# A change to a kernel

A Trainium2 kernel in Tile. Each change is traced through the code before it is run; then its result is given, and at the end why.

## The inputs

From the reference program:

~~~python
D_MODEL = 2048
BATCH = 1
SEQ = 256
DEPTH = 1
N_HEADS = 16
HEAD_DIM = D_MODEL // N_HEADS
N_KV_GROUPS = 4
CMP_BLOCK = 32
CMP_STRIDE = 16
SLC_BLOCK = 64
N_SELECT = 16
WINDOW = 512
Q_BLOCK = 64
PHI_HIDDEN = HEAD_DIM
FORCE_BONUS = 1.0e4
ROPE_THETA = 10000.0
CONV_DIM = D_MODEL
CONV_WIDTH = 3
D_INNER = D_MODEL
SSD_HEAD_DIM = 64
SSD_HEADS = D_INNER // SSD_HEAD_DIM
SSD_GROUPS = 4
SSD_STATE = 128
SSD_CONV = 4
SSD_CHUNK = 128
D_FF = 4 * D_MODEL
PLE_DIM = 256
N_BRANCHES = 3
EPS = 1e-6
KV_DIM = N_KV_GROUPS * HEAD_DIM
SSD_XBC = D_INNER + 2 * SSD_GROUPS * SSD_STATE
PROJ_WIDTHS = (N_HEADS * HEAD_DIM, KV_DIM, KV_DIM, KV_DIM, KV_DIM, KV_DIM, KV_DIM, N_HEADS * 3,
               CONV_DIM, CONV_DIM, CONV_DIM, D_INNER, SSD_XBC, SSD_HEADS, N_BRANCHES * D_MODEL)
PROJ_TOTAL = sum(PROJ_WIDTHS)
kernel_name = 'hybrid_nsa_shortconv_ssd_block'
~~~

The reference program's inputs, by name, type and shape:

~~~text
x: float32 [1, 256, 2048]
p: float32 [1, 1, 256, 256]
positions: int32 [1, 256]
g_mix: float32 [1, 2048]
w_in: float32 [1, 2048, 22608]
nsa_pe_k: float32 [1, 32, 128]
nsa_pe_v: float32 [1, 32, 128]
phi_k_w1: float32 [1, 4096, 128]
phi_k_b1: float32 [1, 128]
phi_k_w2: float32 [1, 128, 128]
phi_k_b2: float32 [1, 128]
phi_v_w1: float32 [1, 4096, 128]
phi_v_b1: float32 [1, 128]
phi_v_w2: float32 [1, 128, 128]
phi_v_b2: float32 [1, 128]
sconv_w: float32 [1, 3, 2048]
ssd_conv_w: float32 [1, 4, 3072]
ssd_conv_b: float32 [1, 3072]
ssd_dt_bias: float32 [1, 32]
ssd_a_log: float32 [1, 32]
ssd_d: float32 [1, 32]
ssd_norm_g: float32 [1, 2048]
w_o: float32 [1, 2048, 2048]
g_mlp: float32 [1, 2048]
w_up: float32 [1, 2048, 8192]
w_down: float32 [1, 8192, 2048]
g_ple: float32 [1, 2048]
w_ple: float32 [1, 256, 2048]
w_ple_gate: float32 [1, 2048, 2048]
g_final: float32 [2048]
~~~

## The kernel

This version passes the check below. Parts that the changes do not touch are left out, as marked.

~~~python
import numpy as np
import concourse.bacc as _bacc
import concourse.bass as bass
import concourse.tile as _tile
from concourse import mybir
from concourse.bass_utils import run_bass_kernel_spmd
F32 = mybir.dt.float32
R32 = mybir.dt.float32r
I32 = mybir.dt.int32
AF = mybir.ActivationFunctionType
OP = mybir.AluOpType
AX = mybir.AxisListType
D = 2048
T = 256
FF = 8192
EPS = 1e-6
NEG = -1.0e30
SCALE = 128 ** -0.5
C_Q, C_KC, C_VC, C_KS, C_VS, C_KW, C_VW = 0, 2048, 2560, 3072, 3584, 4096, 4608
C_GN, C_CB, C_CC, C_CU, C_Z, C_X = 5120, 5168, 7216, 9264, 11312, 13360
C_B, C_C, C_DT, C_GM = 15408, 15920, 16432, 16464
INV_FREQ = [
# ... lines 23 to 31 left out
TURN = [0.1591796875, -2.4750828742980957e-05, 6.421032594516873e-09,
        -3.943512183468556e-13, 7.35089072945172e-17]
NB4, NT, WIDTH, BUDGET, WARM, XB, LAG, NRAW, LAG2, NW = 10, 12, 4, 1200.0, 14, 1, 2, 6, 2, 4
def _units():
    u = [("kc", 0, C_KC), ("ks", 0, C_KS), ("vs", 0, C_VS), ("kw", 0, C_KW), ("vw", 0, C_VW),
         ("vc", 0, C_VC), ("small", 0, 0), ("B", 0, C_B), ("C", 0, C_C)]
    for j in range(4):
        o = 512 * j
        u += [("g0", j, C_GM + o), ("q", j, C_Q + o), ("x", j, C_X + o), ("z", j, C_Z + o),
              ("g2", j, C_GM + 4096 + o), ("cc", j, C_CC + o), ("cu", j, C_CU + o),
              ("cb", j, C_CB + o), ("g1", j, C_GM + 2048 + o)]
    return u
def _pieces(name):
    if name in ("vc", "g0"):
        return [256] * 8
    return [128] * 2 if name == "small" else [256, 256, 128] * 4 if name in ("B", "C") else [512] * 8
class Stream:
    def __init__(self, nc, tc, pool, specs, depth):
        self.nc, self.tc, self.pool, self.specs, self.depth = nc, tc, pool, specs, depth
        self.raw, self.parts, self.nl, self.nv = {}, {}, 0, 0
    def load(self, upto):
        while self.nl <= min(upto, len(self.specs) - 1):
            r = self.pool.tile([128, 1024], F32, tag="raw", name="raw", bufs=self.depth)
            self.nc.sync.dma_start(r, self.specs[self.nl][0])
            self.raw[self.nl] = r
            self.nl += 1
    def convert(self, upto):
        nc = self.nc
        while self.nv <= min(upto, len(self.specs) - 1):
            n = self.specs[self.nv][1]
            self.load(self.nv + self.depth - 1)
            s = self.raw.pop(self.nv)
            w = self.pool.tile([128, 2, 1024], R32, tag="w", name="w", bufs=NW)
            with self.tc.high_priority(offset=2000):
                nc.scalar.activation(w[:, 0], s, AF.Copy)
                nc.vector.tensor_tensor(w[:, 1], s, w[:, 0].bitcast(F32), OP.subtract)
            self.parts[self.nv] = w.rearrange("p a (k n) -> p a k n", n=n)
            self.nv += 1
    def get(self, i):
        self.convert(i + 1)
        return self.parts.pop(i)
class Side:
    def __init__(self, width):
        self.jobs, self.credit, self.width, self.done = [], 0.0, width, set()
    def push(self, g, name=None, needs=()):
        self.jobs.append((g, name, needs))
    def _step(self, job):
        g, name, needs = job
        if not self.done.issuperset(needs):
            return None
        try:
            return next(g)
        except StopIteration:
            self.jobs.remove(job)
            self.done.add(name)
            return 0
    def run(self, ns):
        self.credit = min(self.credit + ns, 2 * ns)
        for job in self.jobs[:self.width]:
            if self.credit <= 0:
                break
            self.credit -= self._step(job) or 0
    def finish(self, *names):
        while any(not names or n in names for _, n, _ in self.jobs):
            for job in self.jobs[:self.width]:
                self._step(job)
def _kern(tc, xT, xn, pT, pos, wbig, consts, colp, rowp, w2p, normg, gfin, cw, scwr, out):
    nc = tc.nc
    V, S, PE, G = nc.vector, nc.scalar, nc.tensor, nc.gpsimd
    from contextlib import ExitStack
    es = ExitStack()
    pool = lambda name, **k: es.enter_context(tc.tile_pool(name=name, **k))
    cst = pool("cst", bufs=1)
    sb = pool("sb", bufs=1)
    psum = pool("psum", bufs=4, space=bass.MemoryType.PSUM)
    dram = pool("dram", bufs=1, space=bass.MemoryType.DRAM)
    def b4(shape, dt=F32, name="b4"):
        return sb.tile(shape, dt, tag="b4", name=name, bufs=NB4)
    def tt(shape, dt=F32, name="t"):
        return sb.tile(shape, dt, tag="t", name=name, bufs=NT)
    def kv(shape, dt=F32, name="kv"):
        return sb.tile(shape, dt, tag="kv", name=name, bufs=9)
    def sm(shape, dt=F32, name="sm"):
        return sb.tile(shape, dt, tag="sm", name=name, bufs=16)
    def acc(shape=(128, 512)):
        return psum.tile(list(shape), F32, tag="acc", name="acc", bufs=4)
    def halves(tag):
        return [psum.tile([128, 2, T], F32, tag=tag, name="half", bufs=4) for _ in range(4)]
    def ps(shape=(128, 512)):
        return psum.tile(list(shape), F32, tag="s", name="s", bufs=4)
    def split(h, lo, src, scale=None):
        if scale is None:
            S.activation(h, src, AF.Copy)
            V.tensor_tensor(lo, src, h.bitcast(F32), OP.subtract)
        else:
            S.activation(h, src, AF.Copy, scale=scale)
            V.scalar_tensor_tensor(lo, src, scale, h.bitcast(F32), op0=OP.mult, op1=OP.subtract)
    def mm3(o, a, b, start, stop):
        (ah, al), (bh, bl) = a, b
        PE.matmul(o, ah, bh, start=start, stop=False)
        PE.matmul(o, ah, bl, start=False, stop=False)
        PE.matmul(o, al, bh, start=False, stop=stop)
    def bc(ap, shape):
        return ap.to_broadcast(list(shape))
    def rowbc(t, off, n):
        return bass.AP(tensor=t.tensor, offset=t.offset + off, ap=[[0, 128], [1, n]])
    def sl(i, n=128):
        return slice(n * i, n * i + n)
    units = _units()
    npiece = wbig.shape[0]
    widths = [w for name, _, _ in units for w in _pieces(name)]
    widths += [512] * (npiece - len(widths))
    ws = Stream(nc, tc, sb, [(wbig[i], widths[i]) for i in range(npiece)], NRAW)
    side = Side(WIDTH)
    cur = [0]
    def both():
        cur[0] += 1
        return ws.get(cur[0] - 1)
    def piece():
        w = both()
        return w[:, 0], w[:, 1]
    zero = tt([128, 512], name="zero")
    V.memset(zero, 0.0)
    zr = tt([128, 512], R32, name="zr")
    S.activation(zr, zero, AF.Copy)
    wu = ps()
    for i in range(WARM):
        PE.matmul(wu, zr[:, 0:128], zr, start=True, stop=True)
    kb = cst.tile([128, 512], F32, name="kb")
    col = cst.tile([128, 155], F32, name="col")
    row = cst.tile([128, 224], F32, name="row")
    posi = cst.tile([128, 2], I32, name="posi")
    xw = tt([128, 2, 128], name="w2raw")
    nc.sync.dma_start(col, colp)
    xr, xb = [], []
    for c in range(4):
        r = b4([128, 4, T], name="xr")
        for h in range(2 if c == 0 else 1):
            q = slice(2 * h, 2 * h + 2) if c == 0 else slice(0, 4)
            nc.sync.dma_start(r[:, q], xT[:, 4 * c + q.start:4 * c + q.stop, :])
            if c == 0:
                ws.load(h)
        xr.append(r)
        if c == 1:
            ws.load(3)
        if c == 2:
            ws.load(4)
        if c == 1:
            nc.sync.dma_start(posi, pos)
            nc.sync.dma_start(kb, consts)
        if c == 2:
            nc.sync.dma_start(row, rowbc(rowp, 0, 224))
            nc.sync.dma_start(xw, w2p)
    def load_xb(c):
        n = len(xb)
        if n < 4 and (n or c >= XB):
            xb.append(kv([128, 2, 512], name="xb"))
            nc.sync.dma_start(xb[n], xn[:, :, sl(n, 512)])
    ident, cbias, tri = kb[:, 0:128], kb[:, 128:256], kb[:, 256:384]
    cmpb = kb[:, 384:416].rearrange("p (m n) -> p m n", m=2)
    cmpm = kb[:, 416:448].rearrange("p (m n) -> p m n", m=2)
    inv = kb[:, 448:512]
    g_mix, g_mlp, g_ple = col[:, 0:16], col[:, 16:32], col[:, 32:48]
    pe_k, pe_v = col[:, 48:80], col[:, 80:112]
    b1k, b1v, b2k = col[:, 112:113], col[:, 113:114], col[:, 114:115]
    cwb = col[:, 115:155].rearrange("p (s a) -> p s a", a=5)
    dtb, alog, dsk, b2v = row[:, 0:32], row[:, 32:64], row[:, 64:96], row[:, 96:224]
    def aT(name):
        return sb.tile([128, 4, 2, T], R32, tag="aT", name=name, bufs=4)
    def part(a, i, kk, q):
        return a[i][:, kk, q] if isinstance(a, tuple) else a[:, kk, i, q]
    hT = []
    for c in range(4):
        a = aT("hT")
        h, lo = a[:, :, 0], a[:, :, 1]
        for k in range(4):
            split(h[:, k], lo[:, k], xr[c][:, k], scale=g_mix[:, 4 * c + k:4 * c + k + 1])
            if c == 0 and k % 2:
                ws.convert(k // 2)
        hT.append(a)
    def rsqrt(dst, ss, n, count):
        v = sm([128, n], name="v")
        V.tensor_scalar(v, ss, 1.0 / count, EPS, op0=OP.mult, op1=OP.add)
        i = sm([128, n], I32, name="i")
        V.tensor_scalar(i, v.bitcast(I32), 1, None, op0=OP.logical_shift_right)
        y = sm([128, n], name="y")
        V.tensor_scalar(y.bitcast(I32), i, -1.0, float(0x5F3759DF), op0=OP.mult, op1=OP.add)
        a = sm([128, n], name="a")
        for k in range(3):
            V.scalar_tensor_tensor(a, y, -0.5, y, op0=OP.mult, op1=OP.mult)
            V.tensor_tensor(a, a, v, OP.mult)
            V.scalar_tensor_tensor(dst if k == 2 else y, a, 1.5, y, op0=OP.add, op1=OP.mult)
    def sumsq(parts, src, m, i):
        scr = tt([128, 512], name="scr")
        S.activation(scr, src, AF.Square, accum_out=parts[:, m, i:i + 1])
    rs = cst.tile([128, 2], F32, name="rs")
    ssp = cst.tile([128, 2, 4], F32, name="ssp")
    trir = cst.tile([128, 128], R32, name="trir")
    cosT = cst.tile([128, 2, 64], F32, name="cosT")
    sinT = cst.tile([128, 2, 2, 64], F32, name="sinT")
    posf = cst.tile([128, 2], F32, name="posf")
    expa = cst.tile([128, 32], F32, name="expa")
    def rstd_job():
        for n in range(4):
            while len(xb) <= n:
                yield None
            for m in range(2):
                sumsq(ssp, xb[n][:, m], m, n)
            yield 600
        ss = cst.tile([128, 2], F32, name="ss")
        V.tensor_reduce(ss, ssp, axis=AX.X, op=OP.add)
        rsqrt(rs, ss, 2, D)
        yield 1000
    def lag(n=0):
        for _ in range(LAG + n):
            yield None
    def rope_tables():
        V.tensor_copy(posf, posi)
        ang = tt([128, 128], name="ang")
        for m in range(2):
            V.tensor_scalar(ang[:, sl(m, 64)], inv, posf[:, m:m + 1], None, op0=OP.mult)
        ah = tt([128, 128], R32, name="ah")
        al = tt([128, 128], name="al")
        S.activation(ah, ang, AF.Copy)
        V.tensor_tensor(al, ang, ah.bitcast(F32), OP.subtract)
        yield 600
        terms = [(1, 3), (0, 4), (1, 2), (0, 3), (1, 1), (0, 2), (1, 0), (0, 1), (0, 0)]
        s = tt([128, 128], name="s")
        def frac(dst, src):
            i = tt([128, 128], I32, name="i")
            f = tt([128, 128], name="f")
            V.tensor_copy(i, src)
            V.tensor_copy(f, i)
            V.tensor_tensor(dst, src, f, OP.subtract)
        for n, (a, d) in enumerate(terms):
            p = tt([128, 128], name="p")
# ... lines 268 to 282 left out
        V.tensor_scalar(c, c, -1.0, 0.25, op0=OP.mult, op1=OP.add)
        tp = 2.0 * float(np.pi)
        S.activation(sinT[:, :, 1], s2, AF.Sin, scale=tp)
        S.activation(sinT[:, :, 0], s2, AF.Sin, scale=-tp)
        S.activation(cosT, c.rearrange("p (m i) -> p m i", m=2), AF.Sin, scale=tp)
        S.activation(expa, alog, AF.Exp)
        S.activation(trir, tri, AF.Copy)
        yield 1500
    scr, scu = {}, {}
    for j in range(4):
        scr[j] = dram.tile([259, 512], F32, name="scrx%d" % j)
        G.dma_start(scr[j][0:3, :], zero[0:3, :])
        scu[j] = dram.tile([258, 512], F32, name="scru%d" % j)
        G.dma_start(scu[j][0:2, :], zero[0:2, :])
    acsd = dram.tile([32, 2, 128], F32, name="acsd")
    kT = [kv([128, 2, 528], R32, name="kT") for _ in range(4)]
    vv = {(b, m): kv([128, 2, 512], R32, name="vv") for b in range(2) for m in range(2)}
    K_AT = {(0, 1): 0, (0, 0): 128, (1, 0): 272, (1, 1): 400}
    vcg = cst.tile([128, 4, 128], R32, name="vcg")
    pc = cst.tile([128, 2, 4, 3, 32], F32, name="pc")
    cbm = cst.tile([128, 2, 4, 128], F32, name="cbm")
    ct1 = cst.tile([128, 2, 512], R32, name="ct1")
    b0 = cst.tile([128, 2, 512], R32, name="b0")
    gt = cst.tile([128, 2, 48], F32, name="gt")
    dtt = cst.tile([128, 2, 32], F32, name="dtt")
    acs = cst.tile([128, 2, 32], F32, name="acs")
    ea = cst.tile([128, 2, 32], F32, name="ea")
    G.memset(pc, 0.0)
    w2h = cst.tile([128, 2, 128], R32, name="w2h")
    w2l = cst.tile([128, 2, 128], R32, name="w2l")
    hN = []
    def norm_job():
        ones = tt([128, 128], R32, name="ones")
        S.activation(ones, ident, AF.Copy, scale=0.0, bias=1.0)
        dg = tt([128, 2, 128], name="dg")
        for m in range(2):
            V.tensor_scalar(dg[:, m], ident, rs[:, m:m + 1], None, op0=OP.mult)
        dh, dl = tt([128, 256], R32, name="dh"), tt([128, 256], R32, name="dl")
        split(dh, dl, dg.rearrange("p m t -> p (m t)"))
        yield 900
        yield from lag()
        p = ps([128, 256])
        PE.matmul(p, ones, dh, start=True, stop=False)
        PE.matmul(p, ones, dl, start=False, stop=True)
        rb = tt([128, 256], name="rb")
        S.activation(rb, p, AF.Copy)
        yield 300
        for c in range(4):
# ... lines 331 to 334 left out
    def renorm():
        for c in range(4):
            a = aT("hN")
            split(a[:, :, 0], a[:, :, 1], xr[c])
            hN.append(a)
    def rope(dst, src, m):
        t = tt([128, 4, 2, 64], name="rt")
        V.tensor_tensor(dst, src, bc(cosT[:, m, None, None, :], [128, 4, 2, 64]), OP.mult)
        for h in range(2):
            V.tensor_tensor(t[:, :, h], src[:, :, 1 - h], bc(sinT[:, m, h, None, :], [128, 4, 64]), OP.mult)
        V.tensor_tensor(dst, dst, t, OP.add)
    def rview(ap):
        return ap.rearrange("p (h a i) -> p h a i", h=4, a=2)
    def transpose4(src):
        p = ps()
        for g in range(4):
            PE.transpose(p[:, sl(g)], src[:, sl(g)], ident)
        return p
    cT = {}
    def k_job(ev, br):
        if br == 2:
            cT[0] = b4([128, 4, T], name="cT")
        rr = []
        for m in range(2):
# ... lines 359 to 363 left out
        for m in range(2):
# ... lines 365 to 367 left out
            else:
                o = K_AT[br, m]
                for g in range(4):
                    split(kT[g][:, 0, o:o + 128], kT[g][:, 1, o:o + 128], p[:, sl(g)])
            yield 900
    def conv_x(j, dst):
        steps = [(hf, m) for hf in range(2) for m in range(2)]
        taps, src = {}, {}
        def load(n):
            hf, m = steps[n]
            if m == 0:
                w, bias = b4([128, 4, 256], name="cw"), tt([128, 256], name="cbias")
                off = (2 * j + hf) * 1280
                G.dma_start(w, rowbc(cw, off, 1024).rearrange("p (a c) -> p a c", a=4))
                G.dma_start(bias, rowbc(cw, off + 1024, 256))
                taps[hf] = w, bias
            src[n] = b4([128, 4, 256], name="cv")
            s = scr[j]
            nc.sync.dma_start(src[n], bass.AP(tensor=s.tensor, offset=s.offset + 128 * m * 512 + 256 * hf,
                                              ap=[[512, 128], [512, 4], [1, 256]]))
# ... lines 388 to 403 left out
    def conv_t(dst, accs, w):
        for s in range(4):
            u, d = accs[:, s], dst[:, s]
            V.tensor_scalar(d, u, w[:, s, 3:4], w[:, s, 4:5], op0=OP.mult, op1=OP.add)
            for i in range(1, 4):
                V.scalar_tensor_tensor(d[:, i:], u[:, :T - i], w[:, s, 3 - i:4 - i], d[:, i:],
                                       op0=OP.mult, op1=OP.add)
# ... lines 411 to 437 left out
    def dt_job(ev):
# ... lines 439 to 447 left out
        n = [128, 64]
        a, e, z, z2, s = (sm(n, name=q) for q in ("a", "e", "z", "z2", "s"))
        V.scalar_tensor_tensor(a, x, -1.0, x, op0=OP.mult, op1=OP.max)
        S.activation(e, a, AF.Exp, scale=-1.0)
        V.tensor_scalar(z, e, 2.0, None, op0=OP.add)
        V.reciprocal(z, z)
# ... lines 454 to 458 left out
        V.scalar_tensor_tensor(s, s, 1.0, z, op0=OP.add, op1=OP.mult)
        V.tensor_scalar(a, x, 0.0, None, op0=OP.max)
        V.scalar_tensor_tensor(f(dtt), s, 2.0, a, op0=OP.mult, op1=OP.add)
        da = sm([128, 2, 32], name="da")
        V.scalar_tensor_tensor(da, dtt, -1.0, bc(expa[:, None, :], [128, 2, 32]), op0=OP.mult, op1=OP.mult)
        dh, dl = sm([128, 64], R32, name="dh"), sm([128, 64], R32, name="dl")
        split(dh, dl, f(da))
        yield 3000
        yield from lag(LAG2)
        p = ps()
        PE.matmul(p[:, 0:64], trir, dh, start=True, stop=False)
        PE.matmul(p[:, 0:64], trir, dl, start=False, stop=True)
        V.tensor_copy(f(acs), p[:, 0:64])
        S.activation(ea, acs, AF.Exp)
        yield 300
        yield from lag(LAG2)
        p = ps()
        o = tt([128, 2, 128], name="acsT")
        for m in range(2):
            PE.transpose(p[0:32, sl(m)], acs[:, m], ident)
        V.tensor_copy(o[0:32], p[0:32, 0:256].rearrange("p (m l) -> p m l", m=2))
        G.dma_start(acsd, o[0:32])
        yield 300
    blk = {}
    def blk_job(which):
        pe = (pe_k, pe_v)[which]
        v = cT[which].rearrange("p g (n s) -> p g n s", s=16)
        for c in range(4):
            a, sh = (v[:, :, 0:15], 8 * c) if c < 2 else (v[:, :, 1:16], 8 * c - 16)
            b = tt([128, 8, 60], name="blk")
            for g in range(4):
                V.tensor_tensor(b[:, :, sl(g, 15)].rearrange("p j n -> p n j"), a[:, g, :, sh:sh + 8],
                                bc(pe[:, None, sl(c, 8)], [128, 15, 8]), OP.add)
            s = b4([128, 8, 2, 64], R32, name="blks")
            G.memset(s.bitcast(F32), 0.0)
            split(s[:, :, 0, 0:60], s[:, :, 1, 0:60], b)
            blk[which, c] = s
            yield 1500
    hp = {}
    def phi_piece(which, c):
        w = both()
        if c == 0:
            hp[which] = ps([128, 2, 128])
        s = blk.pop((which, c))
        for k in range(8):
            st = s[:, k].rearrange("p a n -> p (a n)")
            PE.matmul(hp[which], st, w[:, :, k], start=c == 0 and k == 0, stop=c == 3 and k == 7)
    def phi_job(which):
        q = tt([128, 2, 128], name="hq")
        S.activation(q, hp.pop(which), AF.Copy)
        yield 300
        yield from lag(LAG2)
        p = ps([128, 2, 2, 64])
        for i in range(2):
            PE.transpose(p[:, i].rearrange("p a n -> p (a n)"), q[:, i], ident)
        s = tt([128, 64], name="hs")
        V.tensor_reduce(s, p.rearrange("p a b n -> p n (a b)"), axis=AX.X, op=OP.add)
        h = tt([128, 4, 15], name="hid")
        S.activation(h, s[:, 0:60].rearrange("p (g n) -> p g n", g=4), AF.Silu, bias=(b1k, b1v)[which])
        if which == 0:
            hh, hl = tt([128, 60], R32, name="hh"), tt([128, 60], R32, name="hl")
            split(hh, hl, h.rearrange("p g n -> p (g n)"))
            yield 600
            yield from lag(LAG2)
            p = ps([128, 60])
            mm3(p, (w2h[:, 0], w2l[:, 0]), (hh, hl), True, True)
            k = tt([128, 4, 15], name="kcmp")
            S.activation(k, p.rearrange("p (g n) -> p g n", g=4), AF.Identity, bias=b2k)
            for g in range(4):
                split(kT[g][:, 0, 256:271], kT[g][:, 1, 256:271], k[:, g])
            yield 700
        else:
            hv = b4([128, 2, 4, 4, 32], R32, name="hv")
            G.memset(hv.bitcast(F32), 0.0)
            for r in range(4):
                split(hv[:, 0, :, r, 0:15], hv[:, 1, :, r, 0:15], h)
            yield 1000
            yield from lag(LAG2)
            p = ps()
            for g in range(4):
                st = [hv[:, i, g].rearrange("p r n -> p (r n)") for i in range(2)]
                mm3(p[:, sl(g)], st, (w2h[:, 1], w2l[:, 1]), True, True)
            vc = tt([128, 4, 128], name="vc")
            V.tensor_tensor(vc, p.rearrange("p (g d) -> p g d", g=4), bc(b2v[:, None, :], [128, 4, 128]), OP.add)
            S.activation(vcg, vc, AF.Copy)
            V.tensor_tensor(vcg[64:96], vc[64:96], vcg[64:96].bitcast(F32), OP.subtract)
            yield 1300
    sig0, sig1, sig2, zs, cbe, mg, have = {}, {}, {}, {}, {}, {}, {}
    def merge(j, dst, a, b):
        m = tuple(sorted(dst))
        o = mg[j][:, :, 128 * m[0]:128 * m[-1] + 128]
        new = [x for x in m if x not in have[j]]
        assert len(new) in (0, len(m))
        have[j].update(m)
        if new and b is None:
            V.tensor_copy(o, a)
        elif new:
            V.tensor_tensor(o, a, b, OP.mult)
        elif b is None:
            V.tensor_tensor(o, o, a, OP.add)
        else:
            for s in range(2):
                t = tt([128, 2, 128 * len(m)], name="mt")
                V.tensor_tensor(t, a[:, 2 * s:2 * s + 2], b[:, 2 * s:2 * s + 2], OP.mult)
                V.tensor_tensor(o[:, 2 * s:2 * s + 2], o[:, 2 * s:2 * s + 2], t, OP.add)
    def merged(j):
        if j not in mg:
            mg[j] = kv([128, 4, T], name="mg")
            have[j] = set()
    def attn_job(j, ev):
# ... lines 569 to 574 left out
        yield from lag()
        for m in range(2):
            p = transpose4(rr[m])
            qh, ql = tt([128, 4, 128], R32, name="qh"), tt([128, 4, 128], R32, name="ql")
            split(qh, ql, p.rearrange("p (h t) -> p h t", h=4))
            qq.append((qh, ql))
            yield 600
        yield from lag()
        k0, k1 = kT[j][:, 0], kT[j][:, 1]
        gates = [gt[:, m, 12 * j:12 * j + 12].rearrange("p (h b) -> p h b", b=3) for m in range(2)]
        cs, pt, ot, npv = {}, {}, {}, {}
        def pv(m, v, p):
            if m not in ot:
                ot[m] = ps()
                npv[m] = 0
            n = npv[m]
            npv[m] += 1
            first, last = n == 0, n == (2 if m == 0 else 4)
            if isinstance(v, tuple):
                mm3(ot[m], v, p, first, last)
            else:
                PE.matmul(ot[m], v, p, start=first, stop=last)
        def scores(m, kind, hs):
            qh, ql = qq[m]
            lo, n = {"b": (128, 272), "s": (0, 272), "w": (272, 256)}[kind]
            p = ps()
            for i, h in enumerate(hs):
                mm3(p[:, n * i:n * i + n], (qh[:, h], ql[:, h]), (k0[:, lo:lo + n], k1[:, lo:lo + n]), True, True)
            return p
        def softmax(m, kind, hs, p, e):
            nr, nk = e.shape[1], e.shape[2]
            mx, su, cf = sm([128, 2], name="mx"), sm([128, 2], name="su"), sm([128, 2], name="cf")
            g = gates[m][:, hs[0]:hs[0] + len(hs), :]
            if kind == "b":
                v = p[:, 0:288].rearrange("p (a k) -> p a k", k=144)[:, :, 0:128]
                d, gg = v, g[:, 0, 1:3]
            elif kind == "s":
                v = p[:, None, 0:256]
                d, gg = v[:, :, 0:128], g[:, 0, 1:2]
            else:
                v = p.rearrange("p (a k) -> p a k", k=256)
                d, gg = v[:, :, 128:256], g[:, :, 2]
            V.tensor_tensor(d, d, bc(cbias[:, None, :], [128, nr, 128]), OP.add)
            if kind != "w":
                c = 128 if kind == "b" else 256
                V.tensor_tensor(cs[m][:, hs[0]], p[:, c:c + 16], cmpb[:, m], OP.add)
            V.tensor_reduce(mx[:, :nr], v, axis=AX.X, op=OP.max)
            V.tensor_scalar(mx[:, :nr], mx[:, :nr], -SCALE, None, op0=OP.mult)
            for r in range(nr):
                S.activation(e[:, r], v[:, r], AF.Exp, bias=mx[:, r:r + 1], scale=SCALE, accum_out=su[:, r:r + 1])
            V.reciprocal(cf[:, :nr], su[:, :nr])
            V.tensor_tensor(cf[:, :nr], cf[:, :nr], gg, OP.mult)
            V.tensor_tensor(e, e, bc(cf[:, :nr, None], [128, nr, nk]), OP.mult)
        def spread(m, kind, u, p):
            if (m, kind) not in pt:
                pt[m, kind] = (b4([128, 2, 4, 128], R32, name="pth"), b4([128, 2, 4, 128], R32, name="ptl"))
            h, lo = (x[:, :, 2 * u:2 * u + 2].rearrange("p a h t -> p h a t") for x in pt[m, kind])
            split(h, lo, p.rearrange("p (h a t) -> p h a t", h=2, a=2))
        def values(m, kind):
            ph, pl = (x.rearrange("p a h t -> p a (h t)") for x in pt.pop((m, kind)))
            for a in range(2):
                b, st = {"b": (a, 0), "s": (0, 1 - a), "w": (1, a)}[kind]
                v = vv[b, st]
                pv(m, (v[:, 0, sl(j)], v[:, 1, sl(j)]), (ph[:, a], pl[:, a]))
        def compressed(m):
            s = cs.pop(m)
            mx, su, cf = sm([128, 4], name="mx"), sm([128, 4], name="su"), sm([128, 4], name="cf")
            V.tensor_reduce(mx, s, axis=AX.X, op=OP.max)
            V.tensor_tensor(s, s, bc(mx[:, :, None], [128, 4, 16]), OP.subtract)
            S.activation(s, s, AF.Exp, scale=SCALE)
            V.tensor_tensor(s, s, bc(cmpm[:, m, None, :], [128, 4, 16]), OP.mult)
            V.tensor_reduce(su, s, axis=AX.X, op=OP.add)
            V.tensor_scalar(su, su, 0.5, None, op0=OP.max)
            V.reciprocal(cf, su)
            V.tensor_tensor(cf, cf, gates[m][:, :, 0], OP.mult)
            V.tensor_tensor(s, s, bc(cf[:, :, None], [128, 4, 16]), OP.mult)
            V.tensor_copy(pc[:, m, :, :, 0:16], bc(s[:, :, None, :], [128, 4, 3, 16]))
        seq = [(0, "b", [h]) for h in range(4)] + [(1, "s", [h]) for h in range(4)]
        seq += [(1, "w", [0, 1]), (1, "w", [2, 3])]
        due, et, step = [], {}, 0
        def at(k, f):
            due.append((step + k, f))
        def turn(m, kind, u, e):
            spread(m, kind, u, transpose4(e))
            if u == 1:
                at(1 + LAG, lambda: values(m, kind))
        def turn_compressed(m):
            x = ps()
            for h in range(4):
                PE.transpose(x[0:96, sl(h)], pc[:, m, h].rearrange("p a n -> p (a n)"), ident)
            w = tt([128, 512], R32, name="pct")
            S.activation(w[0:96], x[0:96], AF.Copy)
            V.tensor_tensor(w[32:64], x[32:64], w[32:64].bitcast(F32), OP.subtract)
            at(1 + LAG, lambda: pv(m, vcg[0:96, j], w[0:96]))
        while step < len(seq) or due:
            now = [f for k, f in due if k <= step]
            due = [(k, f) for k, f in due if k > step]
            cost = 600 * len(now)
            for f in now:
                f()
            for m in list(ot):
                if npv[m] == (3 if m == 0 else 5):
                    merged(j)
                    merge(j, [m], ot.pop(m).rearrange("p (h t) -> p h t", h=4), sig0[j][:, :, sl(m)])
                    cost += 600
            if step < len(seq):
                m, kind, hs = seq[step]
                u = hs[0] // 2
                if m not in cs and kind != "w":
                    cs[m] = sm([128, 4, 16], name="cs")
                if (m, kind, u) not in et:
                    et[m, kind, u] = tt([128, 2, 256] if kind == "w" else [128, 2, 2, 128] if kind == "b"
                                        else [128, 2, 1, 256], name="e")
# ... lines 688 to 690 left out
                if hs[-1] % 2:
                    f = "p a k -> p (a k)" if kind == "w" else "p a b k -> p (a b k)"
                    at(1 + LAG, lambda m=m, kind=kind, u=u, e=e.rearrange(f): turn(m, kind, u, e))
                    if kind != "w" and u == 1:
                        compressed(m)
                        cost += 1000
                        at(1 + LAG, lambda m=m: turn_compressed(m))
            step += 1
            yield cost
    def ssd_job(j):
        xs = b4([128, 2, 512], name="xs")
        yield from conv_x(j, xs)
        ng = tt([128, 512], name="ng")
        G.dma_start(ng, rowbc(normg, 512 * j, 512))
        hd = slice(8 * j, 8 * j + 8)
        v8 = lambda a: a.rearrange("p (h d) -> p h d", h=8)
        g = sl(j)
        sth = stl = None
        for m in range(2):
# ... lines 710 to 715 left out
            xdt = tt([128, 512], name="xdt")
            V.tensor_tensor(v8(xdt), v8(xs[:, m]), bc(dtt[:, m, hd, None], [128, 8, 64]), OP.mult)
            xhl = []
            for hf in range(2):
                x = tt([128, 4, 2, 64], R32, name="xhl")
                split(x[:, :, 0], x[:, :, 1], xdt[:, sl(hf, 256)].rearrange("p (h d) -> p h d", h=4))
                xhl.append(x)
            dte = sm([128, 8], name="dte") if m == 0 else None
            y = tt([128, 512], name="y")
            V.tensor_tensor(v8(y), v8(xs[:, m]), bc(dsk[:, hd, None], [128, 8, 64]), OP.mult)
            yield 1900
            yds = []
            for hf in range(2):
                e = es_[hf]
                h0 = 8 * j + 4 * hf
                for h in range(4):
                    V.tensor_scalar(e[:, h], e[:, h], acs[:, m, h0 + h:h0 + h + 1], 0.0,
                                    op0=OP.subtract, op1=OP.min)
                S.activation(e, e, AF.Exp)
                if m == 0:
                    V.tensor_copy(dte[:, sl(hf, 4)], e[:, :, 127])
                V.tensor_tensor(e, e, bc(cbm[:, m, j, None, :], [128, 4, 128]), OP.mult)
                mh, ml = tt([128, 4, 128], R32, name="mh"), tt([128, 4, 128], R32, name="ml")
                split(mh, ml, e)
                yield 1800
                yield from lag()
                yd = ps([128, 4, 2, 64])
                for h in range(4):
                    PE.matmul(yd[:, h].rearrange("p a d -> p (a d)"), mh[:, h],
                              xhl[hf][:, h].rearrange("p a d -> p (a d)"), start=True, stop=False)
                    PE.matmul(yd[:, h, 0], ml[:, h], xhl[hf][:, h, 0], start=False, stop=True)
                yv = y[:, sl(hf, 256)].rearrange("p (h d) -> p h d", h=4)
                for a in range(2):
                    V.tensor_tensor(yv, yv, yd[:, :, a], OP.add)
                yield 700
            if m == 0:
                V.tensor_tensor(v8(xdt), v8(xdt), bc(dte[:, :, None], [128, 8, 64]), OP.mult)
                dh, dl = tt([128, 512], R32, name="dh"), tt([128, 512], R32, name="dl")
                split(dh, dl, xdt)
# ... lines 755 to 782 left out
    def sconv_job(j, u):
# ... lines 784 to 812 left out
        for m in range(2):
# ... lines 814 to 820 left out
            yield 600
    def unit(kind, lhs, accs, before=None, after=None, apart=False):
        for c in range(4):
            if before is not None:
# ... lines 825 to 854 left out
    def half_units(name, dst, after=None):
# ... lines 856 to 874 left out
    def join(dst, u, a):
        S.activation(u, a[:, 1], AF.Copy)
        V.tensor_tensor(dst, a[:, 0], u, OP.add)
    def evac(accs, func, scale=False):
        ev = b4([128, 2, 512], name="ev")
        with tc.high_priority(offset=1000):
            for m in range(2):
                if scale:
                    S.activation(ev[:, m], accs[m], func, scale=rs[:, m:m + 1])
                else:
                    S.activation(ev[:, m], accs[m], func)
        return ev
# ... lines 887 to 915 left out
            def after(c):
                side.finish("blk%d" % w_)
                phi_piece(w_, c)
                if c == 3:
                    side.push(phi_job(w_), "phi%d" % w_)
                    if w_ == 0:
                        side.push(blk_job(1), "blk1")
# ... lines 923 to 988 left out
    def before_wo(c):
        if c == 3:
            side.finish()
        mTs[c] = aT("mT")
        split(mTs[c][:, :, 0], mTs[c][:, :, 1], mg[c])
    def norm_T(n, gains, dst, parts):
        a = aT("h2")
        h, lo = a[:, :, 0], a[:, :, 1]
        for m in range(2):
            sumsq(parts, x1[n][:, m], m, n)
            p = transpose4(x1[n][:, m])
            for k in range(4):
                split(h[:, k, sl(m)], lo[:, k, sl(m)], p[:, sl(k)], scale=gains[:, 4 * n + k:4 * n + k + 1])
            yield 1500
        dst[n] = a
    def rstd(parts, name):
        s = cst.tile([128, 2], F32, name=name + "s")
        r = cst.tile([128, 2], F32, name=name)
        V.tensor_reduce(s, parts, axis=AX.X, op=OP.add)
        rsqrt(r, s, 2, D)
        return r
    h2, ss2 = {}, cst.tile([128, 2, 4], F32, name="ss2")
# ... lines 1011 to 1018 left out
    h3, ss3 = {}, cst.tile([128, 2, 4], F32, name="ss3")
# ... lines 1020 to 1025 left out
    for q in range(4):
        act = {}
        def act_job(a, n, accs):
            h, lo = b4([128, 4, T], R32, name="acth"), b4([128, 4, T], R32, name="actl")
            for i in range(2):
                t, u = tt([128, 2, T], name="a"), tt([128, 2, T], name="al")
                with tc.high_priority(offset=1000):
                    for s in range(2):
                        join(t[:, s], u[:, s], accs[2 * i + s])
                V.scalar_tensor_tensor(t, t, 0.0, t, op0=OP.max, op1=OP.mult)
                split(h[:, sl(i, 2)], lo[:, sl(i, 2)], t)
            a[n] = (h, lo)
        for n in range(4):
            accs = halves(("acc", "s")[n % 2])
            unit("P", _Drain(h2, side) if q == n == 0 else h2, accs)
            if q == n == 0:
                rs2 = rstd(ss2, "rs2")
                r2 = cst.tile([128, 2], F32, name="r2")
# ... lines 1044 to 1055 left out
    def ple(n):
        for a in range(2):
            pp[n + a] = kv([128, 2, 512], name="pp")
            wh, wl = piece()
            for m in range(2):
                p = acc()
                for k in range(2):
                    mm3(p, (pTh[:, k, sl(m)], pTl[:, k, sl(m)]), (wh[:, k], wl[:, k]), k == 0, k == 1)
                S.activation(pp[n + a][:, m], p, AF.Copy)
    ple(0)
    rs3 = None
    ss4 = cst.tile([128, 2, 5], F32, name="ss4")
    dummy = cst.tile([128, 2], F32, name="dummy")
# ... lines 1069 to 1086 left out
    for n in range(4):
# ... lines 1088 to 1093 left out
        for m in range(2):
# ... lines 1095 to 1100 left out
            if m == 0:
# ... lines 1102 to 1106 left out
                continue
            r1 = sm([128, 1], name="r1")
            with tc.high_priority(offset=2000):
                gated(n, m, accs[m], [sl(i, 256) for i in range(2)])
                V.tensor_reduce(s4, ss4[:, m, 0:5], axis=AX.X, op=OP.add)
                v, y, a = sm([128, 1], name="v"), sm([128, 1], name="y"), sm([128, 1], name="a")
                V.tensor_scalar(v, s4, 1.0 / D, EPS, op0=OP.mult, op1=OP.add)
                S.activation(y, v, AF.Sqrt)
# ... lines 1115 to 1120 left out
            for eng, i, q in ((S, 1, 0), (S, 0, 1), (V, 1, 1), (S, 2, 1), (V, 2, 0), (V, 3, 0)):
                rq = (r1, r)[q]
                if eng is S:
                    S.activation(pp[i][:, q], pp[i][:, q], AF.Copy, scale=rq)
                else:
                    V.tensor_scalar(pp[i][:, q], pp[i][:, q], rq, None, op0=OP.mult)
# ... lines 1127 to 1129 left out
class _Drain:
    def __init__(self, parts, side):
        self.parts, self.side = parts, side
    def __getitem__(self, c):
        if c not in self.parts:
            self.side.finish()
        return self.parts[c]
def _pack(w, c0, n=512):
    r = 1024 // n
    k = w.shape[0] // (128 * r)
    return w[:, c0:c0 + n].reshape(k, r, 128, n).transpose(0, 2, 1, 3).reshape(k, 128, 1024)
def _layout(inp):
    a = {k: np.asarray(v) for k, v in inp.items()}
    win, wo, up, dn = a["w_in"][0], a["w_o"][0], a["w_up"][0], a["w_down"][0]
    wple, wg = a["w_ple"][0], a["w_ple_gate"][0]
    ch = []
    for name, j, c in _units():
        if name == "small":
            ch.append(np.concatenate([win[:, C_GN:C_GN + 48], win[:, C_DT:C_DT + 32],
                                      np.zeros((D, 48), np.float32)], axis=1)
                      .reshape(2, 8, 128, 128).transpose(0, 2, 1, 3).reshape(2, 128, 1024))
        elif name in ("B", "C"):
            w1 = a["phi_k_w1" if name == "B" else "phi_v_w1"][0]
            w1 = w1.reshape(2, 16, 128, 128).transpose(0, 2, 1, 3).reshape(2, 128, 2048)
            w1 = w1.reshape(2, 128, 2, 1024).transpose(0, 2, 1, 3).reshape(4, 128, 1024)
            q = np.concatenate([_pack(win, c + 256 * i, 256) for i in range(2)])
            for i in range(4):
                ch += [q[2 * i:2 * i + 2], w1[i:i + 1]]
        elif name in ("vc", "g0"):
            ch += [_pack(win, c + 256 * i, 256) for i in range(2)]
        else:
# ... lines 1161 to 1168 left out
    for n in range(4):
        if n % 2 == 0:
            ch += [_pack(wple, 512 * i) for i in (n, n + 1)]
        ch.append(_pack(wg, 512 * n))
    wbig = np.concatenate(ch, axis=0)
    x = a["x"][0]
    xT = np.ascontiguousarray(x.T.reshape(16, 128, T).transpose(1, 0, 2))
    xn = np.ascontiguousarray(x.reshape(2, 128, D).transpose(1, 0, 2))
    pT = np.ascontiguousarray(a["p"][0, 0].T.reshape(2, 128, T).transpose(1, 0, 2))
    pos = np.ascontiguousarray(a["positions"][0].reshape(2, 128).T)
    t = np.arange(128)
    ident = np.eye(128, dtype=np.float32)
    cb = np.where(t[None, :] <= t[:, None], np.float32(0), np.float32(NEG)).astype(np.float32)
    tri = (t[:, None] <= t[None, :]).astype(np.float32)
    n = np.arange(16)
    ok = (16 * n[None, None, :] + 31 <= t[:, None, None] + 128 * np.arange(2)[None, :, None]) & (n < 15)
    cmpb = np.where(ok, np.float32(0), np.float32(NEG)).astype(np.float32).reshape(128, 32)
    cmpm = ok.astype(np.float32).reshape(128, 32)
    inv = np.broadcast_to(np.array(INV_FREQ, dtype=np.uint32).view(np.float32)[None, :], (128, 64))
    consts = np.ascontiguousarray(np.concatenate([ident, cb, tri, cmpb, cmpm, inv], axis=1))
    cT = lambda v: v.reshape(16, 128).T
    c1 = lambda v: v.reshape(128, 1)
    cwa = np.concatenate([a["ssd_conv_w"][0], a["ssd_conv_b"]], axis=0)
    cb5 = cwa[:, 2048:].reshape(5, 8, 128)
    colp = np.ascontiguousarray(np.concatenate(
        [cT(a["g_mix"][0]), cT(a["g_mlp"][0]), cT(a["g_ple"][0]), a["nsa_pe_k"][0].T, a["nsa_pe_v"][0].T,
         c1(a["phi_k_b1"][0]), c1(a["phi_v_b1"][0]), c1(a["phi_k_b2"][0]),
         cb5.transpose(2, 1, 0).reshape(128, 40)], axis=1))
    scwr = np.ascontiguousarray(a["sconv_w"][0].reshape(3, 4, 512).transpose(1, 0, 2)).reshape(-1)
    rowp = np.concatenate([a["ssd_dt_bias"][0], a["ssd_a_log"][0], a["ssd_d"][0], a["phi_v_b2"][0]])
    w2p = np.ascontiguousarray(np.stack([a["phi_k_w2"][0], a["phi_v_w2"][0]], axis=1))
    cwa = np.ascontiguousarray(cwa[:, :2048].reshape(5, 8, 256).transpose(1, 0, 2)).reshape(-1)
    return {"xT": xT, "xn": xn, "pT": pT, "pos": pos, "wbig": wbig, "consts": consts,
            "colp": colp, "rowp": rowp, "w2p": w2p, "normg": np.ascontiguousarray(a["ssd_norm_g"][0]),
            "gfin": a["g_final"], "cw": cwa, "scwr": scwr}
def kernel(**inputs):
    arrays = _layout(inputs)
    nc = _bacc.Bacc("TRN2", target_bir_lowering=False, num_devices=1,
                    dynamic_dma_scratch_size=4096)
    aps = [nc.dram_tensor(k, list(v.shape), mybir.dt.from_np(v.dtype), kind="ExternalInput").ap()
           for k, v in arrays.items()]
    o = nc.dram_tensor("out", [128, 2, D], F32, kind="ExternalOutput").ap()
    with _tile.TileContext(nc) as tc:
        _kern(tc, *aps, o)
    if not nc.is_finalized():
        nc.finalize()
    r = run_bass_kernel_spmd(nc, [arrays], core_ids=[0])
    y = r.results[0]["out"]
    return np.ascontiguousarray(y.transpose(1, 0, 2).reshape(1, T, D))
~~~

## The check

Each version is built for the chip and then run in the instruction-level simulator with its race detector on. The run must end, and the outputs must be finite and agree with the reference within bounds. A version can fail by a data race, a semaphore race, a deadlock, NaN or inf, wrong values, a read of memory that it has not written, or a refusal by the build. The simulator fills memory that was never written with NaN and refuses most reads of bytes that still belong to an earlier tile. Tile gives a tile its slot at its first write; tiles of one tag take their slots in the order in which the code first writes them, while other ready work may be reordered; a deadlock over slots is found when the kernel is built.

## Change 1, to the kernel above

~~~diff
--- before.py
+++ after.py
@@ -112,7 +112,7 @@
     def kv(shape, dt=F32, name="kv"):
         return sb.tile(shape, dt, tag="kv", name=name, bufs=9)
     def sm(shape, dt=F32, name="sm"):
-        return sb.tile(shape, dt, tag="sm", name=name, bufs=16)
+        return sb.tile(shape, dt, tag="sm", name=name, bufs=13)
     def acc(shape=(128, 512)):
         return psum.tile(list(shape), F32, tag="acc", name="acc", bufs=4)
     def halves(tag):
@@ -157,7 +157,7 @@
     wu = ps()
     for i in range(WARM):
         PE.matmul(wu, zr[:, 0:128], zr, start=True, stop=True)
-    kb = cst.tile([128, 512], F32, name="kb")
+    kb = cst.tile([128, 515], F32, name="kb")
     col = cst.tile([128, 155], F32, name="col")
     row = cst.tile([128, 224], F32, name="row")
     posi = cst.tile([128, 2], I32, name="posi")
@@ -190,7 +190,7 @@
     ident, cbias, tri = kb[:, 0:128], kb[:, 128:256], kb[:, 256:384]
     cmpb = kb[:, 384:416].rearrange("p (m n) -> p m n", m=2)
     cmpm = kb[:, 416:448].rearrange("p (m n) -> p m n", m=2)
-    inv = kb[:, 448:512]
+    inv, vlow, vslot = kb[:, 448:512], kb[:, 512:513], kb[:, 513:515]
     g_mix, g_mlp, g_ple = col[:, 0:16], col[:, 16:32], col[:, 32:48]
     pe_k, pe_v = col[:, 48:80], col[:, 80:112]
     b1k, b1v, b2k = col[:, 112:113], col[:, 113:114], col[:, 114:115]
@@ -298,8 +298,8 @@
     kT = [kv([128, 2, 528], R32, name="kT") for _ in range(4)]
     vv = {(b, m): kv([128, 2, 512], R32, name="vv") for b in range(2) for m in range(2)}
     K_AT = {(0, 1): 0, (0, 0): 128, (1, 0): 272, (1, 1): 400}
-    vcg = cst.tile([128, 4, 128], R32, name="vcg")
-    pc = cst.tile([128, 2, 4, 3, 32], F32, name="pc")
+    vcg = cst.tile([128, 2, 4, 128], R32, name="vcg")
+    pc = cst.tile([128, 2, 4, 4, 16], F32, name="pc")
     cbm = cst.tile([128, 2, 4, 128], F32, name="cbm")
     ct1 = cst.tile([128, 2, 512], R32, name="ct1")
     b0 = cst.tile([128, 2, 512], R32, name="b0")
@@ -528,10 +528,9 @@
                 split(kT[g][:, 0, 256:271], kT[g][:, 1, 256:271], k[:, g])
             yield 700
         else:
-            hv = b4([128, 2, 4, 4, 32], R32, name="hv")
+            hv = b4([128, 2, 4, 8, 16], R32, name="hv")
             G.memset(hv.bitcast(F32), 0.0)
-            for r in range(4):
-                split(hv[:, 0, :, r, 0:15], hv[:, 1, :, r, 0:15], h)
+            split(hv[:, 0, :, :, 0:15], hv[:, 1, :, :, 0:15], bc(h[:, :, None, :], [128, 4, 8, 15]))
             yield 1000
             yield from lag(LAG2)
             p = ps()
@@ -540,8 +539,10 @@
                 mm3(p[:, sl(g)], st, (w2h[:, 1], w2l[:, 1]), True, True)
             vc = tt([128, 4, 128], name="vc")
             V.tensor_tensor(vc, p.rearrange("p (g d) -> p g d", g=4), bc(b2v[:, None, :], [128, 4, 128]), OP.add)
-            S.activation(vcg, vc, AF.Copy)
-            V.tensor_tensor(vcg[64:96], vc[64:96], vcg[64:96].bitcast(F32), OP.subtract)
+            S.activation(vcg[:, 0], vc, AF.Copy)
+            V.scalar_tensor_tensor(vc, vcg[:, 0].bitcast(F32), vlow, vc, op0=OP.mult, op1=OP.add)
+            for s in range(2):
+                S.activation(vcg[:, s], vc, AF.Copy, scale=vslot[:, s:s + 1])
             yield 1300
     sig0, sig1, sig2, zs, cbe, mg, have = {}, {}, {}, {}, {}, {}, {}
     def merge(j, dst, a, b):
@@ -590,10 +591,13 @@
             n = npv[m]
             npv[m] += 1
             first, last = n == 0, n == (2 if m == 0 else 4)
-            if isinstance(v, tuple):
+            if v is not None:
                 mm3(ot[m], v, p, first, last)
-            else:
-                PE.matmul(ot[m], v, p, start=first, stop=last)
+                return
+            o = ot[m].rearrange("p (u s t) -> p s u t", s=2, t=128)
+            assert not first
+            for s in range(2):
+                PE.matmul(o[:, s], vcg[:, s, j], p, start=False, stop=last and s == 1)
         def scores(m, kind, hs):
             qh, ql = qq[m]
             lo, n = {"b": (128, 272), "s": (0, 272), "w": (272, 256)}[kind]
@@ -648,7 +652,7 @@
             V.reciprocal(cf, su)
             V.tensor_tensor(cf, cf, gates[m][:, :, 0], OP.mult)
             V.tensor_tensor(s, s, bc(cf[:, :, None], [128, 4, 16]), OP.mult)
-            V.tensor_copy(pc[:, m, :, :, 0:16], bc(s[:, :, None, :], [128, 4, 3, 16]))
+            V.tensor_copy(pc[:, m, :, 0:3, :], bc(s[:, :, None, :], [128, 4, 3, 16]))
         seq = [(0, "b", [h]) for h in range(4)] + [(1, "s", [h]) for h in range(4)]
         seq += [(1, "w", [0, 1]), (1, "w", [2, 3])]
         due, et, step = [], {}, 0
@@ -659,13 +663,14 @@
             if u == 1:
                 at(1 + LAG, lambda: values(m, kind))
         def turn_compressed(m):
-            x = ps()
-            for h in range(4):
-                PE.transpose(x[0:96, sl(h)], pc[:, m, h].rearrange("p a n -> p (a n)"), ident)
-            w = tt([128, 512], R32, name="pct")
-            S.activation(w[0:96], x[0:96], AF.Copy)
-            V.tensor_tensor(w[32:64], x[32:64], w[32:64].bitcast(F32), OP.subtract)
-            at(1 + LAG, lambda: pv(m, vcg[0:96, j], w[0:96]))
+            x = ps([128, 2, 128])
+            for u in range(2):
+                PE.transpose(x[:, u], pc[:, m, 2 * u:2 * u + 2].rearrange("p h a n -> p (h a n)"), ident)
+            w = tt([128, 2, 128], R32, name="pct")
+            S.activation(w, x, AF.Copy)
+            for r in (slice(32, 64), slice(96, 128)):
+                V.tensor_tensor(w[r], x[r], w[r].bitcast(F32), OP.subtract)
+            at(1 + LAG, lambda: pv(m, None, w))
         while step < len(seq) or due:
             now = [f for k, f in due if k <= step]
             due = [(k, f) for k, f in due if k > step]
@@ -1185,7 +1190,9 @@
     cmpb = np.where(ok, np.float32(0), np.float32(NEG)).astype(np.float32).reshape(128, 32)
     cmpm = ok.astype(np.float32).reshape(128, 32)
     inv = np.broadcast_to(np.array(INV_FREQ, dtype=np.uint32).view(np.float32)[None, :], (128, 64))
-    consts = np.ascontiguousarray(np.concatenate([ident, cb, tri, cmpb, cmpm, inv], axis=1))
+    vlow = np.where(t // 16 % 4 == 1, np.float32(-1), np.float32(0)).astype(np.float32)[:, None]
+    consts = np.ascontiguousarray(np.concatenate([ident, cb, tri, cmpb, cmpm, inv, vlow,
+                                                  t[:, None] // 64 == np.arange(2)], axis=1).astype(np.float32))
     cT = lambda v: v.reshape(16, 128).T
     c1 = lambda v: v.reshape(128, 1)
     cwa = np.concatenate([a["ssd_conv_w"][0], a["ssd_conv_b"]], axis=0)
~~~

### Trace

1. Hunks in order.
- `sm`: tag "sm" goes from 16 to 13 slots.
- `kb`: [128, 512] becomes [128, 515].
- New views `vlow` = `kb[:, 512:513]`, `vslot` = `kb[:, 513:515]`.
- `vcg` becomes [128, 2, 4, 128] R32; `pc` becomes [128, 2, 4, 4, 16].
- `hv` becomes [128, 2, 4, 8, 16], filled by one `split` from a broadcast of `h`.
- `vcg` is built by a Copy, a `scalar_tensor_tensor` on `vc`, and two scaled Copies.
- `pv`: the compressed term becomes two matmuls into strided views of `ot[m]` (PSUM tag "s").
- The `pc` write moves to `[:, m, :, 0:3, :]`.
- `turn_compressed`: two transposes into `x` [128, 2, 128]; `w` split on rows 32:64 and 96:128.
- `consts` gains three columns.

2. Constants. Columns: 128·3 + 32 + 32 + 64 + 1 + 2 = 515, the width of `kb`. `nc.sync.dma_start(kb, consts)` writes all of them. `vlow` is -1 on partitions 16-31 and 80-95. `vslot[:, 0]` is 1 on 0-63 and `vslot[:, 1]` is 1 on 64-127.

3. Space. `vcg` grows from 2048 to 4096 bytes per partition. `pc` shrinks from 2·4·3·32·4 = 3072 to 2048. `kb` gains 12 bytes. The largest printed "sm" tile is [128, 64] fp32, 256 bytes, so three fewer slots save 768. Net growth is about 270 bytes. `hv` stays at 4096, a "b4" slot. The full total needs omitted tiles and cannot be formed.

4. Do 13 "sm" slots suffice? In `dt_job` the printed tiles are a, e, z, z2, s, da, dh, dl: 8, plus possibly `x` from omitted lines. Only `dh` and `dl` outlive `yield 3000`. `rsqrt` holds 4, with no yield inside. `attn_job` holds `cs[m]` over four steps, plus three tiles per `softmax` or `compressed` call that die within the call. `ssd_job` holds `dte`. Long-lived tiles: dh, dl, `cs` (one per attention job, `cs[0]` popped at step 3 before `cs[1]` at step 4), `dte`. With WIDTH 4 that is about 6 or fewer. A slot is given at first write from the free pool, so long-lived tiles do not block the ring. Even 9 of `dt_job` plus the others' long-lived tiles stays at or under 13 on the printed lines. Parts of dt_job, attn_job and ssd_job are left out.

5. `hv`. `G.memset(hv.bitcast(F32), 0.0)` covers all bytes. `split` writes columns 0:15 of 8 replicas, shape [128, 4, 8, 15], from `bc(h[:, :, None, :], ...)`: three free dims with a zero step, read by ScalarE and VectorE from SBUF. Column 15 stays 0. `st` = `hv[:, i, g]` flattened is 8·16 = 128 columns, so output partition r·16 + n holds block n for every r. All 128 partitions of `p[:, sl(g)]` are written.

6. `vcg`. The first Copy puts hi in `vcg[:, 0]`. Then `vc = hi·vlow + vc`: lo on partitions 16-31 and 80-95, the full value elsewhere. All operands start at partition 0 in SBUF, the pointer scalar included. The s = 0 Copy overwrites `vcg[:, 0]`, which VectorE has just read; it also reads the `vc` that this same instruction wrote, so the read-after-write on `vc` orders it. Result per 64-row half: rows 0-15 hi, 16-31 lo, 32-47 hi, 48-63 hi, and zero in the other half. Both slots are fully written.

7. `pc` and `w`. `G.memset(pc, 0.0)` zeroes slot a = 3, and `pc[:, m, :, 0:3, :]` gets three copies of the probabilities. Transpose u reads (h a n) = 2·4·16 = 128 columns, so partition = 64·(h mod 2) + 16a + n. `x` is 1 KiB of one bank, both halves written and then read. After the Copy, rows 0-31 and 64-95 hold hi; the subtracts leave lo in rows 32-47 and 96-111, and 0 in 48-63 and 112-127. Each subtract has one PSUM input and one SBUF input with the same start partition, 32 or 96.

8. Products per half: hi·hi (rows 0-15), v lo·p hi (16-31), v hi·p lo (32-47), hi·0 (48-63). The three terms of the split are all present. With `vcg[:, s, j]` zero outside half s, matmul s contracts only head 2u + s. `o[:, s]` from "p (u s t)" addresses columns (2u + s)·128 + t, which is head 2u + s, matching `w[:, u]`. Free sizes are [2, 128] on both sides, N = 256, inside one bank. Stationary and moving operands are both R32, K = 128.

9. Does `assert not first` hold? LAG = 2, so `at(3, ...)`. For m = 0, step 1 queues turn u = 0 at 4. Step 3 queues turn u = 1 at 6, then `turn_compressed(0)` at 6. At step 6 the list order runs turn first, which queues `values` at 9, then the compressed `pv` at 9. At step 9 `values` makes calls n = 0, 1, and the compressed call is n = 2: not first, and last. For m = 1, step 7 queues both at 10; at step 13 `values(1, "s")` gives n = 0, 1 and the compressed call n = 2; "w" is turned at 12 and gives n = 3, 4 at step 15. The assert holds for both.

10. Written bits. Call n = 0 opens with `start=True` over all 512 columns and 128 partitions, setting every bit in the bank. The Trainium skill, "PSUM — Partial Sum Buffer", states that a matmul without the first flag adds where the bit is set, and that a strided output touches only the columns it addresses. Both strided matmuls therefore add. `ot[m]` owns its bank, so the transposes into `x` clear no bits of it. For m = 0, `stop=True` sits on the s = 1 matmul, which covers heads 1 and 3 only; the same page says the last flag has no observable effect. The merge reads all of `ot[m]`, and the Trainium skill, "TensorE: Matmul & The Clock Gate", states that matmuls complete in program order.

11. NaN sources. Every row that a matmul contracts was written: `pc` by memset, `w` by a full Copy, `vcg` by full Copies. Row n = 15 of `vc` holds the finite bias, and `cmpm` zeroes its probability. The `needs` that place `phi1` before `attn_job` are in omitted lines that the diff leaves alone.

12. Weighing. No fault follows from the printed lines. Possible but unshown: a slot deadlock at 13 "sm" slots (step 4), then a space refusal from about 270 extra bytes (step 3), then a refusal of the strided matmul output. The riskiest new access is `PE.matmul(o[:, s], vcg[:, s, j], p, start=False, ...)`, closed by `assert not first` with the due order of step 9, which places a full-bank `start=True` matmul ahead of it. The version should pass.

Verdict before the run: it passes the check (chance of passing: 70 in 100).

### Result

The version passed the check. It also gave the right result on a Trainium2 chip.

## Why change 1 passed

A near version failed with a data race:

~~~text
PsumBankConflict: PSUM bank conflict (core 0): PE WRITE(s_3098) and the earlier PE WRITE(s_3098) both use PSUM bank 3, partitions 0-31, and nothing orders them: the earlier instruction is PE instruction #1592 and engine PE is only synchronized with PE instructions through #1563. PSUM collision: two Tensor Engine matmuls from different row tiles (stationary operands at SBUF partitions 0 and 64, tiling mode 64x128) write the same PSUM bank quadrant (partitions 0-127 and 0-127) without ordering. The PE array runs different row tiles of one tiling mode concurrently; on trn2 this is NRT error 1004 (PSUM_COLLISION) at 4 or more fp32 columns per matmul and silently wrong sums at 1-2 columns.
[cut]
~~~

From that version to this one (the hunks that bear on the fault; 4 others are left out):

~~~diff
--- before.py
+++ after.py
@@ -299,5 +299,5 @@
     vv = {(b, m): kv([128, 2, 512], R32, name="vv") for b in range(2) for m in range(2)}
     K_AT = {(0, 1): 0, (0, 0): 128, (1, 0): 272, (1, 1): 400}
-    vcg = cst.tile([128, 4, 128], R32, name="vcg")
+    vcg = cst.tile([128, 2, 4, 128], R32, name="vcg")
     pc = cst.tile([128, 2, 4, 4, 16], F32, name="pc")
     cbm = cst.tile([128, 2, 4, 128], F32, name="cbm")
@@ -540,6 +540,8 @@
             vc = tt([128, 4, 128], name="vc")
             V.tensor_tensor(vc, p.rearrange("p (g d) -> p g d", g=4), bc(b2v[:, None, :], [128, 4, 128]), OP.add)
-            S.activation(vcg, vc, AF.Copy)
-            V.scalar_tensor_tensor(vcg, vcg.bitcast(F32), vlow, vc, op0=OP.mult, op1=OP.add)
+            S.activation(vcg[:, 0], vc, AF.Copy)
+            V.scalar_tensor_tensor(vc, vcg[:, 0].bitcast(F32), vlow, vc, op0=OP.mult, op1=OP.add)
+            for s in range(2):
+                S.activation(vcg[:, s], vc, AF.Copy, scale=vslot[:, s:s + 1])
             yield 1300
     sig0, sig1, sig2, zs, cbe, mg, have = {}, {}, {}, {}, {}, {}, {}
@@ -594,7 +596,7 @@
                 return
             o = ot[m].rearrange("p (u s t) -> p s u t", s=2, t=128)
+            assert not first
             for s in range(2):
-                r = slice(64 * s, 64 * s + 64)
-                PE.matmul(o[:, s], vcg[r, j], p[r], start=first, stop=last)
+                PE.matmul(o[:, s], vcg[:, s, j], p, start=False, stop=last and s == 1)
         def scores(m, kind, hs):
             qh, ql = qq[m]
~~~

The weak place is the pair of compressed-term matmuls in `pv`: both write the one PSUM bank of `ot[m]`, on all 128 partitions. The rule, from the message and from the Trainium skill, "PSUM — Partial Sum Buffer": two TensorE writes from different row tiles of one tiling mode must not reach one bank quadrant unordered. On trn2 that gives error 1004 or silently wrong sums.

The near version issued `PE.matmul(o[:, s], vcg[r, j], p[r], start=first, stop=last)` with `r = slice(64 * s, 64 * s + 64)`. Its stationary operands start at SBUF partitions 0 and 64, which matches the message's "tiling mode 64x128". The message names `s_3098`, a tile made by `ps()`, as `ot[m]` is; disjoint columns do not help.

This version issues `PE.matmul(o[:, s], vcg[:, s, j], p, start=False, ...)`. Both operands span 128 partitions from partition 0, so no row tiling arises and queue order suffices. The head is chosen by data instead: `scale=vslot[:, s:s + 1]` zeroes the other 64 rows of `vcg[:, s]`. The kernel before the change issued a single matmul on `vcg[0:96, j]`, so it had no such pair. `start=False` is sound because `values` opens the bank first. The right result on the chip is consistent with this.

The trace in hindsight. Step 8 held the deciding fact, "K = 128" with `vcg[:, s, j]` zero outside half s, but used it only for the values. The trace never asked whether the two matmuls into one bank were different row tiles. Step 10 leaned on program order, which does not keep row tiles apart, and step 12 closed the access on written bits alone. Step 4 rested on left-out lines and an estimate of live tiles; steps 3 and 11 also met left-out lines. The pass settles the 13 "sm" slots, the space growth and the strided matmul output.

To carry over. When a change splits one matmul into several that write the same PSUM tile, check the start partition and row count of each stationary operand. Slices at partitions 0 and 64 are different row tiles and, in one tiling mode and unordered, collide in one bank quadrant, while full 128-row operands with zeroed rows do not.
